# A change to a kernel

A Trainium2 kernel in Tile. Each change is traced through the code before it is run; then its result is given, and at the end why.

## The inputs

From the reference program:

~~~python
D_MODEL = 1024
BATCH = 1
SEQ = 1024
DEPTH = 1
HEAD_DIM = 64
RET_HEADS = 8
DSA_HEADS = 8
RET_WIDTH = RET_HEADS * HEAD_DIM
DSA_WIDTH = DSA_HEADS * HEAD_DIM
MIX_WIDTH = RET_WIDTH + DSA_WIDTH
IDX_HEADS = 8
IDX_DIM = 64
TOPK_MAX = 256
RET_CHUNK = 128
Q_BLOCK = 128
D_FF = 2816
CONV_WIDTH = 3
ROPE_THETA = 10000.0
EPS = 1e-6
IN_SIZES = (RET_WIDTH, RET_WIDTH, RET_WIDTH, RET_WIDTH,
            DSA_WIDTH, HEAD_DIM, HEAD_DIM,
            IDX_HEADS * IDX_DIM, IDX_DIM, IDX_HEADS)
IN_WIDTH = 4 * RET_WIDTH + DSA_WIDTH + 2 * HEAD_DIM + IDX_HEADS * IDX_DIM + IDX_DIM + IDX_HEADS
kernel_name = "hymba_retention_dsa_convglu_sandwich"
_drawn_inputs = setup_inputs
def setup_inputs(seed: int = 0) -> dict:
    key = jax.random.key(seed)
    ks = jax.random.split(key, 11)
    f32 = jnp.float32
    nrm = lambda k, shape, scale: jax.random.normal(k, shape, f32) * scale
    gain = lambda k: 1.0 + 0.02 * jax.random.normal(k, (DEPTH, D_MODEL), f32)
    return {
        "x": jax.random.normal(ks[0], (BATCH, SEQ, D_MODEL), f32),
        "mix_norm_pre": gain(ks[1]),
        "mix_norm_post": gain(ks[2]),
        "w_in": nrm(ks[3], (DEPTH, D_MODEL, IN_WIDTH), D_MODEL ** -0.5),
        "w_out": nrm(ks[4], (DEPTH, MIX_WIDTH, D_MODEL), MIX_WIDTH ** -0.5),
        "ffn_norm_pre": gain(ks[5]),
        "ffn_norm_post": gain(ks[6]),
        "w_up": nrm(ks[7], (DEPTH, D_MODEL, 2 * D_FF), D_MODEL ** -0.5),
        "conv_w": nrm(ks[8], (DEPTH, CONV_WIDTH, 2 * D_FF), CONV_WIDTH ** -0.5),
        "conv_b": nrm(ks[9], (DEPTH, 2 * D_FF), 0.01),
        "w_down": nrm(ks[10], (DEPTH, D_FF, D_MODEL), D_FF ** -0.5),
    }
def setup_inputs(seed=0):
    import zlib
    import numpy as np
    out = dict(_drawn_inputs(seed))
    spreads = {}
    factors = {'mix_norm_post': 3.387, 'ffn_norm_pre': 3.242, 'ffn_norm_post': 4.76, 'conv_b': 6.842}
    for name, (base, spread) in spreads.items():
        noise = np.random.default_rng([zlib.crc32(name.encode()), seed]).standard_normal(out[name].shape)
        drawn = base * np.exp(spread * noise) if base else spread * noise
        out[name] = __import__('jax').numpy.asarray(drawn.astype(out[name].dtype))
    for name, factor in factors.items():
        out[name] = (out[name] * factor).astype(out[name].dtype)
    return out
~~~

## The kernel

This version passes the check below. Parts that the changes do not touch are left out, as marked.

~~~python
import math
from contextlib import ExitStack
import numpy as np
import concourse.bass as bass
import concourse.tile as tile
from concourse import mybir
from concourse._compat import with_exitstack
import concourse._compat as _compat
def _warn_once_fixed(msg, *args, **kwargs):
    kwargs.pop("level", None)
_compat.warn_once_per_call_stack = _warn_once_fixed
_compat.log.warn_once_per_call_stack = _warn_once_fixed
# ... lines 13 to 23 left out
P = 128
S = 1024
D = 1024
T = S // P
K = D // P
HD = 64
FF = 2816
NFT = FF // P
NSTEP = NFT // 2
# ... lines 33 to 36 left out
MISC = 200
# ... lines 38 to 42 left out
def hybrid_layer(ctx: ExitStack, tc: tile.TileContext, io, out):
    nc = tc.nc
    pe, act, dve, pool, sp = nc.tensor, nc.scalar, nc.vector, nc.gpsimd, nc.sync
    glob = ctx.enter_context(tc.tile_pool(name="glob", bufs=1))
    wpool = ctx.enter_context(tc.tile_pool(name="wpool", bufs=NW))
    rpool = ctx.enter_context(tc.tile_pool(name="rpool", bufs=NRAW))
    psb = ctx.enter_context(tc.tile_pool(name="psb", bufs=2, space=PSUM))
    psm = ctx.enter_context(tc.tile_pool(name="psm", bufs=1, space=PSUM))
    pst = ctx.enter_context(tc.tile_pool(name="pst", bufs=2, space=PSUM))
    ctx.enter_context(tc.manual_schedule())
    def big_ps():
        return psb.tile([P, 1024], F32, name="big")
    def mm_ps(i):
        return psm.tile([P, 512], F32, name=("ma", "mb")[i % 2])
    def tr_ps():
        return pst.tile([P, 512], F32, name="tr")
    h_dram = tc.dram_tile([T, P, D], F32, name="h_scratch")
    BIG = glob.tile([P, T, 2, K, P], F32R, name="BIG")
# ... lines 61 to 64 left out
    ss = glob.tile([P, T], F32, name="ss")
    s3 = glob.tile([P, T, 3], F32, name="s3")
    rstd1 = glob.tile([P, T], F32, name="rstd1")
    ajunk = glob.tile([P, S], mybir.dt.uint8, name="ajunk")
# ... lines 69 to 73 left out
    def sumsq(src, acc):
        n = src.shape[-1]
        act.activation(ajunk[:, :n], src, AF.Square, accum_out=acc)
    def split(hi, lo, src, lo_eng):
        act.copy(hi, src)
        lo_eng.tensor_tensor(lo, src, hi.bitcast(F32), op=ALU.subtract)
    def flat(x):
        return x.rearrange("p a b -> p (a b)")
# ... lines 82 to 94 left out
    WM, WO, WF = 0, 6 * K, 8 * K
    wt, wraw = {}, {}
    st_ = {"dma": 0, "split": 0, "free": NW}
    def w_dma():
        while st_["dma"] < min(st_["split"] + NRAW, len(wlist)):
            i = st_["dma"]
            wraw[i] = rpool.tile([P, 512], F32, name="raw")
            sp.dma_start(wraw[i], wlist[i])
            st_["dma"] += 1
    def tick(n=1, eng=None):
        for _ in range(n):
            i = st_["split"]
            if i < min(st_["free"], len(wlist)):
                w = wpool.tile([P, 2, 512], F32R, name="w")
                split(w[:, 0], w[:, 1], wraw.pop(i), eng or pool)
                wt[i] = w
                st_["split"] += 1
            w_dma()
    def w_free(used):
        st_["free"] = max(st_["free"], used + NW)
    def w_need(n):
        while st_["split"] < n:
            assert st_["split"] < st_["free"]
            tick()
    def mm3(ps, lh, ll, rh, rl, start, stop):
# ... lines 120 to 133 stand in the diff
    VV = pa.tile([P, T, 192], F32R, name="VV")
    isc = pa.tile([P, off(T)], F32, name="isc")
    cmask = pa.tile([P, P], F32, name="cmask")
    cbias = pa.tile([P, 2 * P], F32, name="cbias")
# ... lines 138 to 142 left out
    proj_stack = att.enter_context(ExitStack())
    prope = proj_stack.enter_context(tc.tile_pool(name="rope", bufs=1, reuse_waits="tile"))
    ropeC = prope.tile([P, T, HD], F32, name="ropeC")
    ropeS = prope.tile([P, T, HD], F32, name="ropeS")
    def rope(eng, dst, tmp, src, t, h):
        cb = ropeC[:, t, None, :].to_broadcast([P, h, HD])
        sb = ropeS[:, t, None, :].to_broadcast([P, h, HD])
        eng.tensor_tensor(dst, src, cb, op=ALU.mult)
        eng.tensor_tensor(tmp[:, :, 0:32], src[:, :, 32:64], sb[:, :, 0:32], op=ALU.mult)
        eng.tensor_tensor(tmp[:, :, 32:64], src[:, :, 0:32], sb[:, :, 32:64], op=ALU.mult)
        eng.tensor_tensor(dst, dst, tmp, op=ALU.add)
    def head_T(st, qT, g):
        tr = tr_ps()
        for j in range(4):
            pe.transpose(tr[:, j * P:(j + 1) * P], flat(st[:, 4 * g + j]).bitcast(F32), ident)
        act.copy(flat(qT[:, 4 * g:4 * g + 4, :]), tr)
    def dots(big, qT, h, kk, N):
        for c in range(0, N, 512):
            e = min(c + 512, N)
            pe.matmul(big[:, c:e], qT[:, h, :], kk[:, 0, c:e], start=True, stop=False)
            pe.matmul(big[:, c:e], qT[:, h, :], kk[:, 1, c:e], start=False, stop=True)
    with ExitStack() as p1:
        pi = p1.enter_context(tc.tile_pool(name="ik", bufs=1, reuse_waits="tile"))
        ik = pi.tile([P, 2, S], F32R, name="ik")
        with ExitStack() as p0:
            pwm = p0.enter_context(tc.tile_pool(name="wmisc", bufs=1, reuse_waits="tile"))
            px = p0.enter_context(tc.tile_pool(name="xin", bufs=2, reuse_waits="tile"))
            px3 = p0.enter_context(tc.tile_pool(name="xin3", bufs=3, reuse_waits="tile"))
            pw = p0.enter_context(tc.tile_pool(name="miscw", bufs=2, reuse_waits="tile"))
            wm = pwm.tile([P, 2, K, MISC], F32R, name="wm")
            xs = {}
            def x_dma(t):
                xr = px.tile([P, K, P], F32, name="xr")
                sp.dma_start(xr, io["xT"][t].rearrange("p (k n) -> p k n", k=K))
# ... lines 177 to 194 stand in the diff
                mst[t] = (raw, rot)
# ... lines 196 to 205 stand in the diff
            def misc_T(t):
                st = mst.pop(t)
                tr = tr_ps()
                for j in range(4):
                    pe.transpose(tr[:, j * P:(j + 1) * P],
                                 st[:, j // 2, j % 2].rearrange("p a b -> p (a b)").bitcast(F32), ident)
                ts = slice(t * P, (t + 1) * P)
                tv = tr.rearrange("p (a b) -> p a b", a=4)
                act.copy(ik[:, :, ts], tv[:, 0:2])
                dve.tensor_copy(ak[:, :, ts], tv[:, 2:4])
            wr = []
            xs[0] = (px.tile([P, K, P], F32, name="xr"),)
            sp.dma_start(xs[0][0], io["xT"][0].rearrange("p (k n) -> p k n", k=K))
            for hf in range(2):
                wr.append(px3.tile([P, D], F32, name="xt")[:, :4 * MISC].rearrange("p (a b) -> p a b", a=4))
                act.dma_start(wr[hf], io["w_misc"][:, 4 * hf:4 * hf + 4, :])
            xt0 = px3.tile([P, D], F32, name="xt")
            sp.dma_start(xt0, io["x"][0:P, :])
            xs[0] += (xt0,)
            x_dma(1)
# ... lines 226 to 235 stand in the diff
                if t < T:
                    ps = mm_ps(t)
                    for k in range(K):
# ... lines 239 to 247 stand in the diff
                    misc_T(t - 2)
                if t >= 2:
                    tick()
            sp.dma_start(cmask, io["cmask"])
# ... lines 252 to 269 stand in the diff
            big = big_ps()
            dots(big, iqT[t], h, ik, N)
            rl = prl.tile([P, S], F32, name="rl")
            act.activation(rl[:, :N], big[:, :N], AF.Relu)
            if h == 0:
                dve.tensor_scalar(acc, rl[:, :N], iw[:, t, 0:1], None, op0=ALU.mult)
            else:
                dve.scalar_tensor_tensor(acc, rl[:, :N], iw[:, t, h:h + 1], acc, op0=ALU.mult, op1=ALU.add)
# ... lines 278 to 303 stand in the diff
    NU = 4 * T
    blocks = list(range(2, T))
    nb = len(blocks)
    with ExitStack() as p2:
        po = p2.enter_context(tc.tile_pool(name="ro", bufs=1, reuse_waits="tile"))
        junk = po.tile([P, S], mybir.dt.uint8, name="junk")
        ro = po.tile([P, T, 512], F32, name="ro")
# ... lines 311 to 316 stand in the diff
        causT = pr1.tile([P, P], F32, name="causT")
        for n, d in (("zet", zet), ("epsx", epsx), ("gC", gC), ("causT", causT)):
            sp.dma_start(d, io[n])
        qb = pr1.tile([P, 2, P], F32, name="qbd")
        dve.memset(qb, 0.0)
        def count(i, thr, op):
            t = blocks[i]
            N = P * (t + 1)
            dve.tensor_scalar(junk[:, :N], isc[:, off(t):off(t) + N], thr, None, op0=op, op1=ALU.add,
                              accum_out=cnt[:, i:i + 1])
        def search_begin(step):
            if step > 0:
                dve.tensor_scalar(cand[:, :nb], cur[:, :nb], 1 << (31 - step), None, op0=ALU.bitwise_xor)
        def search_count(step, i):
            count(i, 0.0 if step == 0 else cand[:, i:i + 1].bitcast(F32), ALU.is_ge)
        def search_end(step):
            if step == 0:
                dve.tensor_scalar(cur[:, :nb], cnt[:, :nb], float(TOPK), -1.0, op0=ALU.is_lt, op1=ALU.mult)
            else:
                dve.tensor_scalar(upd[:, :nb], cnt[:, :nb], float(TOPK), float(1 << (31 - step)),
                                  op0=ALU.is_ge, op1=ALU.mult)
                dve.tensor_tensor(cur[:, :nb], cur[:, :nb], upd[:, :nb], op=ALU.bitwise_xor)
        ru = {}
        rstate = {}
        def ret_evac(u, ps):
            c, t = divmod(u, T)
# ... lines 343 to 352 stand in the diff
            pool.tensor_tensor(kz, kz, zet[:, 2 * c:2 * c + 2, None].to_broadcast([P, 2, HD]),
                               op=ALU.mult)
            ru[u] = {"v": v, "rot": rot}
        def ret_T(u):
            d = ru[u]
            tr = tr_ps()
            pe.transpose(tr[:, 0:P], flat(d["rot"][:, 0:2, :]), ident)
            pe.transpose(tr[:, P:2 * P], flat(d["rot"][:, 2:4, :]), ident)
            qkT = pr.tile([P, 2, P], F32, name="qkT")
            act.copy(flat(qkT), tr[:, 0:256])
            act.copy(qb[0:64, 0, :], tr[0:64, 0:P])
            act.copy(qb[64:128, 1, :], tr[64:128, 0:P])
            d["qkT"] = qkT
        def ret_S(u):
            d = ru[u]
            sc = tr_ps()
            pe.matmul(sc[:, 0:256], d["qkT"][:, 1, :], flat(qb), start=True, stop=True)
            d["sc"] = sc
        def ret_mask(u):
            d = ru[u]
            sT = pr.tile([P, 2, P], F32, name="sT")
            for j in range(2):
                h = 2 * (u // T) + j
                dve.scalar_tensor_tensor(sT[:, j, :], d["sc"][:, j * P:(j + 1) * P], float(GC[h]) ** -1, causT,
                                         op0=ALU.mult, op1=ALU.mult)
            d["sT"] = sT
        def ret_O(u):
            c, t = divmod(u, T)
# ... lines 381 to 408 stand in the diff
            ru[u]["orr"] = orr
        def ret_N(u):
# ... lines 411 to 419 stand in the diff
            N = P * (t + 1)
            x = isc[:, off(t):off(t) + N]
            thr = cur[:, i:i + 1].bitcast(F32)
            eq = psel.tile([P, S], BF, name="eq")
            count(i, thr, ALU.is_gt)
            dve.tensor_scalar(cnt[:, i:i + 1], cnt[:, i:i + 1], -2.0, 2.0 * TOPK, op0=ALU.mult, op1=ALU.add)
            dve.tensor_scalar(eq[:, :N], x, thr, None, op0=ALU.is_equal)
            pre = psel.tile([P, S], F32, name="pre")
            dve.tensor_tensor_scan(pre[:, :N], eq[:, :N], eq[:, :N], 0.0, ALU.add, ALU.add)
            dve.scalar_tensor_tensor(eq[:, :N], pre[:, :N], cnt[:, i:i + 1], eq[:, :N], op0=ALU.is_le, op1=ALU.mult)
            dve.scalar_tensor_tensor(x, x, thr, eq[:, :N], op0=ALU.is_gt, op1=ALU.add)
            dve.tensor_scalar(x, x, 1.0, 1e30, op0=ALU.subtract, op1=ALU.mult)
# ... lines 432 to 497 stand in the diff
        act.copy(m0[:, t, :], ps)
        sumsq(ps, s3[:, t, 0:1])
    with ExitStack() as p3:
        pq = p3.enter_context(tc.tile_pool(name="aqw", bufs=2, reuse_waits="tile"))
        pp = p3.enter_context(tc.tile_pool(name="pp", bufs=5, reuse_waits="tile"))
        pt = p3.enter_context(tc.tile_pool(name="pt", bufs=2, reuse_waits="tile"))
        ps1 = p3.enter_context(tc.tile_pool(name="sacc", bufs=1, reuse_waits="tile"))
        qTs, units, sacc, sts = {}, [], {}, {}
# ... lines 506 to 515 stand in the diff
            for g in range(2):
                head_T(sts[b], qTs[b], g)
            del sts[b]
        def logits(i, j, d):
# ... lines 520 to 526 left out
            big = big_ps()
            dots(big, qTs[b], h0 + j, ak, N)
            z = pp.tile([P, S], F32, name="z")
            dve.tensor_tensor_reduce(z[:, :N], big[:, :N], bias, -0.125, 3e38, ALU.add, ALU.min,
                                     d["mx"][:, j:j + 1])
            d["z"].append(z)
# ... lines 533 to 560 left out
        def av(i, g, d):
# ... lines 562 to 564 left out
            if g == 0:
                d["av"] = mm_ps(1)
            o = d["av"][:, :n * P]
            for a, kt in enumerate(kts):
                vv = VV[:, kt, lo:lo + P]
                pe.matmul(o, vv, ph[:, a * n * P:(a + 1) * n * P], start=(kt == 0), stop=False)
                pe.matmul(o, vv, pl[:, a * n * P:(a + 1) * n * P], start=False, stop=(kt == b))
        def combine(i, d):
# ... lines 573 to 576 left out
            o = d["av"]
            c0 = (h0 % 4) * P
            a, e = (slice(0, 64), slice(64, 128)) if h0 < 4 else (slice(64, 128), slice(0, 64))
            sv = s[a, c0:c0 + n * P]
# ... lines 581 to 587 stand in the diff
            for _ in range(n):
                if mx_["t"] is None:
# ... lines 590 to 604 stand in the diff
        for i in range(len(units) + 1):
            d = {}
            new = i < len(units)
            if new:
                b, h0, n = units[i]
            ng = 0
            if prev is not None:
# ... lines 612 to 644 left out
            if new:
                norm(i, n - 2 if n == 4 else 1, d)
            AV(3)
            if new and n == 4:
# ... lines 649 to 655 stand in the diff
                    mixq.append(pb)
            if new and h0 + n == 8 and 2 <= b + 1 < T:
                prep_T(b + 1)
            prev = (i, d) if new else None
        mix_piece(100)
    att.close()
    with ExitStack() as p4:
        pm = p4.enter_context(tc.tile_pool(name="mix1", bufs=1, reuse_waits="tile"))
        pw = p4.enter_context(tc.tile_pool(name="mix2", bufs=2, reuse_waits="tile"))
        pn = p4.enter_context(tc.tile_pool(name="mix3", bufs=3, reuse_waits="tile"))
        gp = pm.tile([P, D], F32, name="gp")
        g2 = pm.tile([P, D], F32, name="g2")
        hns, xres = {}, {}
        def x_again(t):
            xres[t] = pw.tile([P, D], F32, name="xr")
# ... lines 671 to 675 left out
        def residual(t, ps):
            sumsq(ps, s3[:, t, 1:2])
            r = pn.tile([P, 2], F32, name="r")
            pool.tensor_tensor(r[:, 0:1], s3[:, t, 0:1], s3[:, t, 1:2], op=ALU.add)
            rsqrt_mean(r[:, 0:1], r[:, 0:1], 1, D)
            hh = pw.tile([P, D], F32, name="hh")
            dve.scalar_tensor_tensor(hh[:, 512:], ps, r[:, 0:1], gp[:, 512:], op0=ALU.mult, op1=ALU.mult)
            dve.scalar_tensor_tensor(hh[:, :512], m0[:, t, :], r[:, 0:1], gp[:, :512], op0=ALU.mult, op1=ALU.mult)
            pool.tensor_tensor(hh, hh, xres.pop(t), op=ALU.add)
            if t + 2 < T:
                x_again(t + 2)
            return r, hh
        def renorm(t, r, hh):
            sumsq(hh, s3[:, t, 2:3])
            act.dma_start(h_dram[t], hh)
            rsqrt_mean(r[:, 1:2], s3[:, t, 2:3], 1, D)
            hn = pn.tile([P, D], F32, name="hn")
            dve.scalar_tensor_tensor(hn, hh, r[:, 1:2], g2, op0=ALU.mult, op1=ALU.mult)
            hns[t] = hn
        def hn_T(t):
            hn = hns.pop(t)
            for g in range(2):
                tr = tr_ps()
                for j in range(4):
                    k = 4 * g + j
                    pe.transpose(tr[:, j * P:(j + 1) * P], hn[:, k * P:(k + 1) * P], ident)
# ... lines 702 to 718 stand in the diff
            for k in range(K):
                w = wt[base + k]
                ts = slice(4 * hf, 4 * hf + 4)
                mm3(big[:, hf * 512:(hf + 1) * 512], w[:, 0, m * P:(m + 1) * P], w[:, 1, m * P:(m + 1) * P],
                    BIG[:, ts, 0, k, :], BIG[:, ts, 1, k, :], k == 0, k == K - 1)
                if last and k > 0:
                    w_free(base + k)
# ... lines 726 to 732 stand in the diff
        hn_T(T - 1)
        for m in range(2):
            up_half(first[m], pos, m, 1, False)
    aqs.close()
    with ExitStack() as p5:
        pacc = p5.enter_context(tc.tile_pool(name="acc", bufs=1, reuse_waits="tile"))
        pg = p5.enter_context(tc.tile_pool(name="glu", bufs=4, reuse_waits="tile"))
        py = p5.enter_context(tc.tile_pool(name="y", bufs=4, reuse_waits="tile"))
# ... lines 741 to 743 left out
        def conv(big, ft):
            y = py.tile([P, S], F32, name="y")
            cp = convp[:, ft, :]
            act.activation(y, big, AF.Identity, bias=cp[:, 3:4], scale=cp[:, 2:3])
# ... lines 748 to 758 stand in the diff
            hres[t] = py.tile([P, D], F32, name="y")
            sp.dma_start(hres[t], h_dram[t])
        def finish(t):
            r = ss2[:, t, 0:1]
            pool.tensor_tensor(r, r, ss2[:, t, 1:2], op=ALU.add)
            rsqrt_mean(r, r, 1, D)
            for c in range(2):
                a = acc[:, t, c * 512:(c + 1) * 512]
# ... lines 767 to 775 stand in the diff
                        gl = glu[2 * s + f]
                        w = wt[base + 2 * f + c]
                        ts = slice(t * P, (t + 1) * P)
                        mm3(ps, gl[:, 0, ts], gl[:, 1, ts], w[:, 0], w[:, 1], f == 0, f == 1)
                    a = acc[:, t, c * 512:(c + 1) * 512]
                    if s == 0:
                        act.copy(a, ps)
                    else:
                        dve.tensor_tensor(a, ps, a, op=ALU.add)
                    if last:
                        sumsq(a, ss2[:, t, c:c + 1])
                    tick()
                if last:
# ... lines 789 to 791 left out
                        h_again(t + 2)
            w_free(base + 4)
            if last:
# ... lines 795 to 822 stand in the diff
        return _C
    f = np.float32
    inv = f(10000.0) ** (-np.arange(0, HD, 2, dtype=f) / f(HD))
    ang = np.arange(S, dtype=f)[:, None] * inv[None, :]
    c, s = np.cos(ang).astype(f), np.sin(ang).astype(f)
    C = np.concatenate([c, c], 1).reshape(T, P, HD).transpose(1, 0, 2)
    Sn = np.concatenate([-s, s], 1).reshape(T, P, HD).transpose(1, 0, 2)
    lg = np.log(1.0 - 2.0 ** (-5.0 - np.arange(8, dtype=np.float64)))
    pos = np.arange(P, dtype=np.float64)[:, None]
    xi = np.exp(lg[None] * (pos + 1.0))
    i = np.arange(P)
    gC = np.exp(lg * P)
    _C.update({
        "ident": np.eye(P, dtype=f), "ropeC": C, "ropeS": Sn,
        "zet": 0.125 * np.exp(lg[None] * (P - 1.0 - pos)),
# ... lines 838 to 846 left out
def kernel(x, mix_norm_pre, mix_norm_post, w_in, w_out, ffn_norm_pre, ffn_norm_post, w_up, conv_w, conv_b, w_down):
# ... lines 848 to 852 left out
    rq, rk, rv, rg, aq, ak, av, iq, ik, iw = [wi[:, a:b] for a, b in zip(o[:-1], o[1:])]
    chunks = [iq]
    for c in range(4):
        sl = slice(c * P, (c + 1) * P)
# ... lines 857 to 890 left out
~~~

## The check

Each version is built for the chip and then run in the instruction-level simulator with its race detector on. The run must end, and the outputs must be finite and agree with the reference within bounds. A version can fail by a data race, a semaphore race, a deadlock, NaN or inf, wrong values, a read of memory that it has not written, or a refusal by the build. The simulator fills memory that was never written with NaN and refuses most reads of bytes that still belong to an earlier tile. Tile gives a tile its slot at its first write; tiles of one tag take their slots in the order in which the code first writes them, while other ready work may be reordered; a deadlock over slots is found when the kernel is built.

## Change 1, to the kernel above

~~~diff
--- before.py
+++ after.py
@@ -120,14 +120,18 @@
         pe.matmul(ps, lh, rh, start=start, stop=False)
         pe.matmul(ps, lh, rl, start=False, stop=False)
         pe.matmul(ps, ll, rh, start=False, stop=stop)
-    def token_rows(ps, t, base, last, k0, k1):
-        w_need(base + k1)
-        for k in range(k0, k1):
-            w = wt[base + k]
-            mm3(ps, BIG[:, t, 0, k, :], BIG[:, t, 1, k, :], w[:, 0], w[:, 1], k == 0, k == K - 1)
-            if last and k > 0:
-                w_free(base + k)
-                tick()
+    def rows(ps, t, base, k):
+        w_need(base + k + 1)
+        w = wt[base + k]
+        mm3(ps, BIG[:, t, 0, k, :], BIG[:, t, 1, k, :], w[:, 0], w[:, 1], k == 0, k == K - 1)
+    def pair_rows(pp, t0, base, k, last):
+        for j in range(2):
+            rows(pp[j], t0 + j, base, k)
+        if last:
+            w_free(base + k + 1)
+    def big_pair():
+        big = big_ps()
+        return big[:, :512], big[:, 512:]
     att = ctx.enter_context(ExitStack())
     pa = att.enter_context(tc.tile_pool(name="att", bufs=1, reuse_waits="tile"))
     ak = pa.tile([P, 2, S], F32R, name="ak")
@@ -177,18 +181,29 @@
                 xt = px3.tile([P, D], F32, name="xt")
                 sp.dma_start(xt, io["x"][t * P:(t + 1) * P, :])
                 xs[t] = (xr, xt)
-            def x_proc(t):
-                xr, xt = xs.pop(t)
+            def x_scale(t):
+                xr = xs[t][0]
                 for hf in range(2):
                     ks = slice(4 * hf, 4 * hf + 4)
                     dve.tensor_tensor(xr[:, ks], xr[:, ks], g1[:, ks, None].to_broadcast([P, 4, P]), op=ALU.mult)
-                    split(BIG[:, t, 0, ks, :], BIG[:, t, 1, ks, :], xr[:, ks], dve)
-                sumsq(xt, ss[:, t:t + 1])
+            def x_hi(t):
+                xr = xs[t][0]
+                for hf in range(2):
+                    ks = slice(4 * hf, 4 * hf + 4)
+                    act.copy(BIG[:, t, 0, ks, :], xr[:, ks])
+            def x_lo(t):
+                xr = xs[t][0]
+                for hf in range(2):
+                    ks = slice(4 * hf, 4 * hf + 4)
+                    dve.tensor_tensor(BIG[:, t, 1, ks, :], xr[:, ks], BIG[:, t, 0, ks, :].bitcast(F32),
+                                      op=ALU.subtract)
+            def x_stat(t):
+                sumsq(xs.pop(t)[1], ss[:, t:t + 1])
                 rsqrt_mean(rstd1[:, t:t + 1], ss[:, t:t + 1], 1, D)
             mst = {}
             def misc_evac(t, ps):
                 raw = pw.tile([P, 256], F32, name="mr")
-                act.mul(raw[:, :MISC], ps[:, :MISC], rstd1[:, t:t + 1])
+                dve.tensor_scalar(raw[:, :MISC], ps[:, :MISC], rstd1[:, t:t + 1], None, op0=ALU.mult)
                 rot = pw.tile([P, 2, HD], F32, name="mrot")
                 tmp = pw.tile([P, 2, HD], F32, name="mtmp")
                 rope(pool, rot, tmp, raw[:, :128].rearrange("p (a b) -> p a b", a=2), t, 2)
@@ -196,10 +211,11 @@
             def misc_split(t):
                 raw, rot = mst[t]
                 st = pw.tile([P, 2, 2, 2, HD], F32R, name="mst")
-                for d in range(2):
-                    split(st[:, :, 0, d, :], st[:, :, 1, d, :], rot, dve)
-                for d in (0, 128):
-                    act.copy(VV[:, t, d:d + 64], raw[:, 128:192])
+                rb = rot[:, :, None, :].to_broadcast([P, 2, 2, HD])
+                act.copy(st[:, :, 0], rb)
+                dve.tensor_tensor(st[:, :, 1], rb, st[:, :, 0].bitcast(F32), op=ALU.subtract)
+                vb = VV[:, t].rearrange("p (a b) -> p a b", a=3)
+                act.copy(vb[:, 0:3:2], raw[:, None, 128:192].to_broadcast([P, 2, HD]))
                 dve.tensor_tensor(VV[:, t, 64:128], raw[:, 128:192], VV[:, t, 0:64].bitcast(F32), op=ALU.subtract)
                 dve.tensor_scalar(iw[:, t, :], raw[:, 192:200], ISW, None, op0=ALU.mult)
                 mst[t] = st
@@ -226,10 +242,17 @@
             sp.dma_start(ropeC, io["ropeC"])
             sp.dma_start(ropeS, io["ropeS"])
             sp.dma_start(ident, io["ident"])
-            split(wm[:, 0, 0:4], wm[:, 1, 0:4], wr[0], pool)
-            x_proc(0)
-            split(wm[:, 0, 4:8], wm[:, 1, 4:8], wr[1], pool)
+            x_scale(0)
+            for hf in range(2):
+                act.copy(wm[:, 0, 4 * hf:4 * hf + 4], wr[hf])
+                pool.tensor_tensor(wm[:, 1, 4 * hf:4 * hf + 4], wr[hf], wm[:, 0, 4 * hf:4 * hf + 4].bitcast(F32),
+                                   op=ALU.subtract)
+                ks = slice(4 * hf, 4 * hf + 4)
+                act.copy(BIG[:, 0, 0, ks, :], xs[0][0][:, ks])
+            x_lo(0)
+            x_stat(0)
             w_dma()
+            x_scale(1)
             for t in range(T + 2):
                 if t + 2 < T:
                     x_dma(t + 2)
@@ -239,9 +262,13 @@
                         mm3(ps[:, :MISC], BIG[:, t, 0, k, :], BIG[:, t, 1, k, :], wm[:, 0, k], wm[:, 1, k],
                             k == 0, k == K - 1)
                 if t + 1 < T:
-                    x_proc(t + 1)
+                    x_hi(t + 1)
+                    x_lo(t + 1)
+                    x_stat(t + 1)
                 if 0 <= t - 1 < T:
                     misc_split(t - 1)
+                if t + 2 < T:
+                    x_scale(t + 2)
                 if t < T:
                     misc_evac(t, ps)
                 if 0 <= t - 2:
@@ -252,18 +279,21 @@
             sp.dma_start(cbias, io["cbias"])
         pw = p1.enter_context(tc.tile_pool(name="iqw", bufs=2, reuse_waits="tile"))
         prl = p1.enter_context(tc.tile_pool(name="relu", bufs=3, reuse_waits="tile"))
-        iqT = {}
+        iqT, ist = {}, {}
         def iq_evac(t, ps):
             raw = pw.tile([P, 8, HD], F32, name="pr")
             act.mul(flat(raw), ps, rstd1[:, t:t + 1])
             rot = pw.tile([P, 8, HD], F32, name="rot")
             tmp = pw.tile([P, 8, HD], F32, name="tmp")
-            rope(pool, rot, tmp, raw, t, 8)
-            return rot
-        def iq_split(rot):
+            rope(dve, rot, tmp, raw, t, 8)
             st = pw.tile([P, 8, 2, HD], F32R, name="st")
             split(st[:, :, 0, :], st[:, :, 1, :], rot, dve)
-            return st
+            ist[t] = st
+        def iq_T(t):
+            iqT[t] = pw.tile([P, 8, P], F32R, name="qT")
+            st = ist.pop(t)
+            for g in range(2):
+                head_T(st, iqT[t], g)
         def iscore_head(t, h):
             N = P * (t + 1)
             acc = isc[:, off(t):off(t) + N]
@@ -278,26 +308,30 @@
             if h == 7:
                 dg = isc[:, off(t) + N - P:off(t) + N]
                 dve.tensor_tensor(dg, dg, cmask, op=ALU.min)
-        ist = {}
-        for t in range(2, T + 2):
-            if t < T:
-                ps = mm_ps(t)
+        head_start = None
+        for t0 in range(2, T + 4, 2):
+            if t0 < T:
+                pp = mm_ps(0), mm_ps(1)
+            elif t0 == T:
+                pp = head_start = mm_ps(0), mm_ps(1)
             for k in range(K):
-                if t < T:
-                    token_rows(ps, t, WM, t == T - 1, k, k + 1)
-                if t - 2 in iqT:
-                    iscore_head(t - 2, k)
-                if t - 1 in ist:
-                    if k == 5:
-                        ist[t - 1] = iq_split(ist[t - 1])
-                        iqT[t - 1] = pw.tile([P, 8, P], F32R, name="qT")
-                    if k >= 6:
-                        head_T(ist[t - 1], iqT[t - 1], k - 6)
-                if t < T and k % 2:
+                if t0 < T:
+                    pair_rows(pp, t0, WM, k, t0 == T - 2)
+                elif t0 == T:
+                    pair_rows(pp, 0, WM + K, k, False)
+                if t0 > 2 and t0 - 2 < T and k in (3, 5):
+                    iq_T(t0 - 2 + (k > 3))
+                if k < 4 and t0 - 3 in iqT:
+                    iscore_head(t0 - 3, 2 * k)
+                    iscore_head(t0 - 3, 2 * k + 1)
+                if k >= 4 and t0 - 2 in iqT:
+                    iscore_head(t0 - 2, 2 * k - 8)
+                    iscore_head(t0 - 2, 2 * k - 7)
+                if k in (2, 4, 6, 7):
                     tick()
-            if t < T:
-                ist[t] = iq_evac(t, ps)
-        w_free(WM + K)
+            if t0 < T:
+                iq_evac(t0, pp[0])
+                iq_evac(t0 + 1, pp[1])
     aqs = ctx.enter_context(ExitStack())
     paq = aqs.enter_context(tc.tile_pool(name="aq", bufs=1, side="right", reuse_waits="tile"))
     aq = paq.tile([P, T, 512], F32, name="aq")
@@ -311,6 +345,7 @@
         p2r = p2.enter_context(ExitStack())
         pr1 = p2r.enter_context(tc.tile_pool(name="ret1", bufs=1, reuse_waits="tile"))
         pr = p2r.enter_context(tc.tile_pool(name="ret", bufs=2, reuse_waits="tile"))
+        pr4 = p2r.enter_context(tc.tile_pool(name="ret4", bufs=4, reuse_waits="tile"))
         zet = pr1.tile([P, 8], F32, name="zet")
         epsx = pr1.tile([P, 8], F32, name="epsx")
         gC = pr1.tile([P, 4], F32, name="gC")
@@ -343,10 +378,10 @@
             rs = rstd1[:, t:t + 1]
             qk = pr1.tile([P, 4, HD], F32, name="qk")
             act.mul(flat(qk), ps[:, 0:256], rs)
-            v = pr.tile([P, 2, HD], F32, name="v")
+            v = pr4.tile([P, 2, HD], F32, name="v")
             act.mul(flat(v), ps[:, 256:384], rs)
             act.activation(ro[:, t, 2 * c * HD:(2 * c + 2) * HD], ps[:, 384:512], AF.Silu, scale=rs)
-            rot = pr.tile([P, 4, HD], F32, name="rrot")
+            rot = pr4.tile([P, 4, HD], F32, name="rrot")
             tmp = pr1.tile([P, 4, HD], F32, name="rtmp")
             rope(pool, rot, tmp, qk, t, 4)
             kz = rot[:, 2:4, :]
@@ -381,28 +416,29 @@
             d = ru[u]
             v, kz = d["v"], d["rot"][:, 2:4, :]
             if t == 0:
-                rstate["R"] = pr.tile([P, P], F32, name="R")
+                rstate["R"] = pr1.tile([P, P], F32, name="R")
                 dve.memset(rstate["R"], 0.0)
             R = rstate["R"]
-            big = d["big"] = big_ps()
-            pe.matmul(big[:, 0:P], d["qkT"][:, 0, :], R, start=True, stop=False)
+            o = d["o"] = mm_ps(u)
+            pe.matmul(o[:, 0:P], d["qkT"][:, 0, :], R, start=True, stop=False)
             for j in range(2):
-                pe.matmul(big[:, j * HD:(j + 1) * HD], d["sT"][:, j, :], v[:, j, :], start=False, stop=(j == 1))
+                pe.matmul(o[:, j * HD:(j + 1) * HD], d["sT"][:, j, :], v[:, j, :], start=False, stop=(j == 1))
             if t < T - 1:
-                pe.matmul(big[:, 512:512 + P], flat(kz), flat(v), start=True, stop=True)
+                d["s"] = tr_ps()
+                pe.matmul(d["s"][:, 0:P], flat(kz), flat(v), start=True, stop=True)
             osq = pr.tile([P, 2], F32, name="osq")
             for j in range(2):
-                act.activation(ajunk[:, :HD], big[:, j * HD:(j + 1) * HD], AF.Square, scale=0.125,
+                act.activation(ajunk[:, :HD], o[:, j * HD:(j + 1) * HD], AF.Square, scale=0.125,
                                accum_out=osq[:, j:j + 1])
             d["osq"] = osq
         def ret_R(u):
             c, t = divmod(u, T)
             if t < T - 1:
-                R, big = rstate["R"], ru[u]["big"]
+                R, s = rstate["R"], ru[u]["s"]
                 for j in range(2):
                     sl = slice(j * HD, (j + 1) * HD)
                     dve.scalar_tensor_tensor(R[sl, sl], R[sl, sl], gC[sl, c:c + 1],
-                                             big[sl, 512 + j * HD:512 + (j + 1) * HD], op0=ALU.mult, op1=ALU.add)
+                                             s[sl, sl], op0=ALU.mult, op1=ALU.add)
             orr = pr.tile([P, 2], F32, name="orr")
             pool.tensor_tensor(orr, ru[u]["osq"], epsx[:, 2 * c:2 * c + 2], op=ALU.add)
             pool.tensor_tensor(orr, orr, nhalf[:, :2], op=ALU.pow)
@@ -411,9 +447,9 @@
             c, t = divmod(u, T)
             d = ru.pop(u)
             o = ro[:, t, 2 * c * HD:(2 * c + 2) * HD]
-            on = pr.tile([P, 2, HD], F32, name="on")
+            on = pr1.tile([P, 2, HD], F32, name="on")
             for j in range(2):
-                act.mul(on[:, j], d["big"][:, j * HD:(j + 1) * HD], d["orr"][:, j:j + 1])
+                act.mul(on[:, j], d["o"][:, j * HD:(j + 1) * HD], d["orr"][:, j:j + 1])
             pool.tensor_tensor(o, o, flat(on), op=ALU.mult)
         def select(i):
             t = blocks[i]
@@ -432,66 +468,96 @@
         def aq_evac(t, ps):
             raw = po.tile([P, 8, HD], F32, name="aqr")
             act.mul(flat(raw), ps, rstd1[:, t:t + 1])
-            tmp = po.tile([P, 8, HD], F32, name="aqt")
-            rope(pool, aq[:, t, :].rearrange("p (a b) -> p a b", a=8), tmp, raw, t, 8)
+            tmp = po.tile([P, 4, HD], F32, name="aqt")
+            dst = aq[:, t, :].rearrange("p (a b) -> p a b", a=8)
+            for g in (0, 4):
+                rope(pool, dst[:, g:g + 4], tmp, raw[:, g:g + 4], t, 4)
         def ret_out(t):
             tr = tr_ps()
             for j in range(4):
                 pe.transpose(tr[:, j * P:(j + 1) * P], ro[:, t, j * P:(j + 1) * P], ident)
             split(flat(BIG[:, t, 0, 0:4, :]), flat(BIG[:, t, 1, 0:4, :]), tr, dve)
         psel = None
-        for u in range(NU + T + 1):
-            if u == NU + 2:
+        NP = NU // 2
+        for i in range(NP + T // 2 + 1):
+            if i == NP + 2:
                 p2r.close()
                 psel = p2.enter_context(tc.tile_pool(name="sel", bufs=1, reuse_waits="tile"))
-            live = u < NU + T
+            ret, live = i < NP, i < NP + T // 2
+            c, t0 = divmod(2 * i, T)
+            base = WM + K + c * K
             if live:
-                ps = mm_ps(u)
-                base, t = (WM + K + (u // T) * K, u % T) if u < NU else (WM + 5 * K, u - NU)
-            def piece(a, b):
-                if live:
-                    token_rows(ps, t, base, t == T - 1, a, b)
-            two, one = 0 <= u - 2 < NU, 0 <= u - 1 < NU
-            srch = u < NU
-            if srch:
-                search_begin(u)
-                search_count(u, 0)
-                search_count(u, 1)
-            piece(0, 2)
+                pp = head_start if i == 0 else big_pair()
+            A2, A = 2 * i - 4, 2 * i - 2
+            two, one = 0 <= A2 < NU, 0 <= A < NU
+            def piece(k):
+                if live and i > 0:
+                    pair_rows(pp, t0, base, k, t0 == T - 2)
+            def counts(step, *ix):
+                if ret:
+                    for x in ix:
+                        search_count(step, x)
+            s0, s1 = 2 * i, 2 * i + 1
+            piece(0)
+            if ret:
+                search_begin(s0)
+            counts(s0, 0, 1)
             if two:
-                ret_O(u - 2)
-                ret_R(u - 2)
-            if srch:
-                search_count(u, 2)
+                ret_O(A2)
+            piece(1)
+            counts(s0, 2)
+            if two:
+                ret_R(A2)
+            piece(2)
             tick()
-            piece(2, 5)
+            counts(s0, 3)
+            if two:
+                ret_O(A2 + 1)
+                ret_N(A2)
+            piece(3)
+            counts(s0, 4)
+            if two:
+                ret_R(A2 + 1)
             if one:
-                ret_T(u - 1)
+                ret_T(A)
+            piece(4)
+            tick()
+            counts(s0, 5)
+            if ret:
+                search_end(s0)
+                search_begin(s1)
+            if one:
+                ret_S(A)
+                ret_mask(A)
             if two:
-                ret_N(u - 2)
-            if srch:
-                search_count(u, 3)
-                search_count(u, 4)
-            piece(5, 7)
+                ret_N(A2 + 1)
+            counts(s1, 0, 1)
+            piece(5)
             if one:
-                ret_S(u - 1)
-                ret_mask(u - 1)
-            if u > NU + 2:
-                for tt in ([0, 1] if u == NU + 3 else []) + [u - 1 - NU]:
-                    ret_out(tt)
-            if srch:
-                search_count(u, 5)
-                search_end(u)
-            piece(7, 8)
+                ret_T(A + 1)
+            if i > NP:
+                ret_out(2 * (i - NP) - 2)
+            piece(6)
             tick()
-            if u < NU:
-                ret_evac(u, ps)
+            counts(s1, 2, 3)
+            if one:
+                ret_S(A + 1)
+                ret_mask(A + 1)
+            if i > NP:
+                ret_out(2 * (i - NP) - 1)
+            piece(7)
+            tick()
+            counts(s1, 4, 5)
+            if ret:
+                search_end(s1)
+                ret_evac(2 * i, pp[0])
+                ret_evac(2 * i + 1, pp[1])
             elif live:
-                aq_evac(t, ps)
-            if t == T - 1:
-                w_free(base + K)
-            if psel is not None and u - NU - 2 < nb:
-                select(u - NU - 2)
+                aq_evac(t0, pp[0])
+                aq_evac(t0 + 1, pp[1])
+            if psel is not None:
+                for x in range(3 * (i - NP - 2), min(3 * (i - NP - 1), nb)):
+                    select(x)
     proj_stack.close()
     m0 = aq
     def mix0_done(t, ps):
@@ -506,10 +572,10 @@
         for b in range(T):
             n = 4 if b < 2 else 2
             units += [(b, h0, n) for h0 in range(0, 8, n)]
-        def prep_split(b):
+        def prep_split(b, eng):
             st = pp.tile([P, S], F32, name="z")
             st = st.bitcast(F32R).rearrange("p (a c d) -> p a c d", a=8, c=2)
-            split(st[:, :, 0, :], st[:, :, 1, :], aq[:, b, :].rearrange("p (a c) -> p a c", a=8), pool)
+            split(st[:, :, 0, :], st[:, :, 1, :], aq[:, b, :].rearrange("p (a c) -> p a c", a=8), eng)
             sts[b] = st
         def prep_T(b):
             qTs[b] = pq.tile([P, 8, P], F32R, name="aqT")
@@ -581,7 +647,7 @@
             act.copy(sv, o[e, :n * P])
             dve.tensor_tensor(sv, o[a, :n * P], sv, op=ALU.add)
             if h0 + n == 8:
-                split(flat(BIG[:, b, 0, 4:8, :]), flat(BIG[:, b, 1, 4:8, :]), s, pool)
+                split(flat(BIG[:, b, 0, 4:8, :]), flat(BIG[:, b, 1, 4:8, :]), s, dve if b == T - 1 else pool)
         mixq = []
         mx_ = {"t": None, "k": 0}
         def mix_piece(n):
@@ -590,15 +656,18 @@
                     if not mixq:
                         return
                     mx_["t"], mx_["k"] = mixq.pop(0), 0
-                    mx_["ps"] = mm_ps(0)
+                    mx_["ps"] = mm_ps(0 if mx_["t"] < T - 1 else 1)
                 k, t = mx_["k"], mx_["t"]
-                token_rows(mx_["ps"], t, WO, t == T - 1, k, k + 1)
+                rows(mx_["ps"], t, WO, k)
+                if t == T - 1:
+                    w_free(WO + k + 1)
+                    tick()
                 mx_["k"] += 1
                 if mx_["k"] == K:
                     mix0_done(t, mx_["ps"])
                     mx_["t"] = None
-        prep_split(0)
-        prep_split(1)
+        prep_split(0, dve)
+        prep_split(1, dve)
         prep_T(0)
         prep_T(1)
         prev = None
@@ -649,7 +718,7 @@
                 expo(i, 3, d)
                 norm(i, 3, d)
             if new and h0 == (4 if n == 4 else 2) and 2 <= b + 1 < T:
-                prep_split(b + 1)
+                prep_split(b + 1, pool)
             if prev is not None:
                 combine(pi_, pd)
                 if ph0 + pn == 8:
@@ -702,17 +771,25 @@
                 split(flat(BIG[:, t, 0, 4 * g:4 * g + 4, :]), flat(BIG[:, t, 1, 4 * g:4 * g + 4, :]), tr, dve)
         x_again(1)
         rr = {}
-        for t in range(T):
-            ps = mm_ps(t)
-            token_rows(ps, t, WO + K, t == T - 1, 0, 4)
-            if t >= 1:
-                renorm(t - 1, *rr.pop(t - 1))
-            if t >= 2:
-                hn_T(t - 2)
-            token_rows(ps, t, WO + K, t == T - 1, 4, 8)
-            tick()
-            rr[t] = residual(t, ps)
-        w_free(WO + 2 * K)
+        for i in range(T // 2 + 1):
+            t0 = 2 * i
+            live = t0 < T
+            if live:
+                pp = big_pair()
+                for k in range(K):
+                    pair_rows(pp, t0, WO + K, k, t0 == T - 2)
+                    if k == 1 and t0 - 3 in hns:
+                        hn_T(t0 - 3)
+                    if k == 3 and i > 0:
+                        renorm(t0 - 2, *rr.pop(t0 - 2))
+                    if k == 5 and i > 0:
+                        renorm(t0 - 1, *rr.pop(t0 - 1))
+                    if k == 6 and i > 0:
+                        hn_T(t0 - 2)
+                    if k in (2, 4, 6, 7):
+                        tick(1, dve if k == 4 else pool)
+                for j in range(2):
+                    rr[t0 + j] = residual(t0 + j, pp[j])
         pos = WF
         def up_half(big, base, m, hf, last):
             w_need(base + K)
@@ -726,7 +803,9 @@
                 if k % 2:
                     tick()
         first = [big_ps(), big_ps()]
+        hn_T(T - 3)
         up_half(first[0], pos, 0, 0, False)
+        renorm(T - 2, *rr.pop(T - 2))
         renorm(T - 1, *rr.pop(T - 1))
         hn_T(T - 2)
         up_half(first[1], pos, 1, 0, False)
@@ -748,11 +827,11 @@
             dve.scalar_tensor_tensor(y[:, 1:], big[:, :S - 1], cp[:, 1:2], y[:, 1:], op0=ALU.mult, op1=ALU.add)
             dve.scalar_tensor_tensor(y[:, 2:], big[:, :S - 2], cp[:, 0:1], y[:, 2:], op0=ALU.mult, op1=ALU.add)
             return y
-        def gate(yg, yu, ft):
-            act.activation(yg, yg, AF.Silu)
+        def gate(yg, yu):
             dve.tensor_tensor(yg, yg, yu, op=ALU.mult)
+        def gate_split(yg, ft):
             gl = pg.tile([P, 2, S], F32R, name="gl")
-            split(gl[:, 0, :], gl[:, 1, :], yg, dve)
+            split(gl[:, 0, :], gl[:, 1, :], yg, pool)
             glu[ft] = gl
         hres = {}
         def h_again(t):
@@ -767,9 +846,11 @@
                 dve.scalar_tensor_tensor(a, a, r, gfb[:, c * 512:(c + 1) * 512], op0=ALU.mult, op1=ALU.mult)
                 (dve if t == T - 1 and c else pool).tensor_tensor(a, a, hres[t][:, c * 512:(c + 1) * 512], op=ALU.add)
                 sp.dma_start(out[t * P:(t + 1) * P, c * 512:(c + 1) * 512], a)
-        def down(s, base, last):
+        def down(s, base, last, work):
             w_need(base + 4)
             for t in range(T):
+                if work and t >= 1:
+                    work.pop(0)()
                 for c in range(2):
                     ps = mm_ps(t) if c == 0 else tr_ps()
                     for f in range(2):
@@ -795,28 +876,37 @@
                 finish(T - 1)
         for s in range(NSTEP):
             base = pos
+            work = []
             for pair in range(2):
                 if s == 0 and pair == 0:
                     bigs = first
+                    yg = conv(bigs[0], 0)
                 else:
-                    bigs = [big_ps(), big_ps()]
-                    for hf in range(2):
-                        up_half(bigs[0], base, 2 * pair, hf, False)
-                    for hf in range(2):
-                        up_half(bigs[1], base, 2 * pair + 1, hf, pair == 1 and hf == 1)
-                yg = conv(bigs[0], 4 * s + 2 * pair)
+                    bigs = []
+                    for m in range(2):
+                        bigs.append(big_ps())
+                        for hf in range(2):
+                            up_half(bigs[m], base, 2 * pair + m, hf, pair == 1 and m == 1 and hf == 1)
+                            if work:
+                                work.pop(0)()
+                        if m == 0:
+                            yg = conv(bigs[0], 4 * s + 2 * pair)
+                act.activation(yg, yg, AF.Silu)
                 yu = conv(bigs[1], 4 * s + 2 * pair + 1)
-                gate(yg, yu, 2 * s + pair)
+                work += [lambda yg=yg, yu=yu: gate(yg, yu),
+                         lambda yg=yg, ft=2 * s + pair: gate_split(yg, ft)]
             w_free(base + K)
             pos += K
             if s > 0:
-                down(s - 1, pos, False)
+                down(s - 1, pos, False, work)
                 pos += 4
+            while work:
+                work.pop(0)()
         gfb = py.tile([P, D], F32, name="y")
         sp.dma_start(gfb, io["gffn"].partition_broadcast(P))
         h_again(0)
         h_again(1)
-        down(NSTEP - 1, pos, True)
+        down(NSTEP - 1, pos, True, [])
 _C = {}
 def _consts():
     if _C:
~~~

### Trace

1. The diff in order:
 - `token_rows` becomes `rows`/`pair_rows` (two tokens per weight tile, `w_free(base + k + 1)`), plus `big_pair` (the two 512-column halves of one `big` tile).
 - `x_proc` becomes `x_scale/x_hi/x_lo/x_stat`; `misc_evac` moves to DVE; `misc_split` uses broadcast copies.
 - The start-up order of the `wm` split changes.
 - The iq loop runs in pairs, with `head_start` on `ma`/`mb`.
 - Retention: `pr4`; `R` and `on` move to `pr1`; outputs go to `mm_ps(u)` and the state sum to `tr_ps()`; the loop is paired and `aqt` is halved.
 - `prep_split(b, eng)`, the `combine` engine, and `mix_piece` on `mb` for the last token.
 - The output projection is paired, and the renorm/hn_T order changes.
 - GLU: `gate_split` and a deferred `work` list.

2. Weights. `WM = 0`, `WO = 48`, `WF = 64`. The old code needed 8 tiles with nothing freed, so NW is at least 8. iq: at t0=6, k=7, `w_free(8)` gives free = 8+NW. Head start needs up to 16, which is met. Retention c=0 frees to 16 at i=3; c=1 (i=4) needs 24 ≤ 16+NW. c=3 frees to 40; aq (i=16..19, base 40) frees to 48. The mix frees to 56, p4 to 64, and up needs 72. The assert in `w_need` holds. Each free follows both tokens' matmuls, so no refill is coded ahead of a reader.

3. x pipeline. `x_scale(0)` and `x_scale(1)` are explicit; trip t scales t+2 after `x_dma(t + 2)`, covering 2..7. `x_hi(t + 1)` runs one trip after its scale. Slot of `xr`: `x_dma(2)` at t=0 takes xr(0), whose readers `act.copy(BIG[:, 0, 0...` and `x_lo(0)` stand above it. At t=3, `x_dma(5)` takes xr(3), read at t=2. `xs.pop` is in `x_stat`, the last user.

4. Can `x_dma(1)` block? Its `xt` is the fourth tile of a three-slot tag, taking wr[0]'s slot, and is coded before wr[0]'s readers. Those are `act.copy(wm[:, 0, ...])` for hf=0, now ahead of any ACT copy of BIG, and the pool subtract. Neither needs `xt`(1) or a later SP transfer, only the ACT-issued load. No cycle forms. wr[1]'s copy follows the BIG copy of xr(0), which waits on `x_scale(0)`; that needs xr(0), queued before. The load of `g1` is left out, and its use there existed through the old `x_proc(0)`.

5. `misc_split` shapes. `st` is [P,2,2,2,64], so `st[:, :, 0]` is [P,2,2,64], matching `rb`. `rb` has three free dimensions with a zero step. Is that legal in DVE `tensor_tensor`? The Trainium skill's DVE scalar-operand page describes the `tensor_tensor` layout as three 3-D patterns, and the SBUF page keeps the partition count out of the step pairs, so three fit. `vb[:, 0:3:2]` selects columns 0..63 and 128..191, the same places as before; the lo part then reads 0:64. `misc_evac` reads PSUM through a single tensor input with an SBUF [P,1] scalar, which is allowed.

6. iq loop, t0 = 2,4,6,8,10. t0=4: `iq_T(2)` at k=3, `iq_T(3)` at k=5, scores for 2 in k=4..7. t0=6: scores 3 in k=0..3, `iq_T(4)` at k=3 taking qT(2)'s slot (scores 2 finished at t0=4), scores 4 from k=4, `iq_T(5)` taking qT(3)'s slot, finished at k=3. t0=8: scores 5 and 6. t0=10: scores 7; `t0 - 2 < T` is false. All eight heads of blocks 2..7 are made. `st` has two slots; both are popped before the next `iq_evac`.

7. `head_start` holds `ma` and `mb` from t0=8. Does anything rewrite them before evacuation? t0=10 allocates none, i=0 skips `piece`, and `ret_evac(0)`/`ret_evac(1)` read them at its end. The first `mm_ps(u)` is in `ret_O` at i=2. Nothing intervenes.

8. Accumulation groups. The PSUM page says a first matmul clears written bits over its 2 KiB bank. The halves of `big_pair` are separate 2 KiB banks, as are `ma` and `mb`, so interleaved tokens do not clear each other. In `ret_O` the one `start=True` covers columns 0:128 of `o`; the two halves then accumulate. The state sum sits in its own `tr` bank.

9. Retention slots. `tr`: s(A2) is read by `ret_R(A2)` before the next `tr`; s(A2+1) by its `ret_R` before `ret_T(A)`; sc is read by `ret_mask` before `ret_T(A + 1)`. Two slots suffice. `v`/`rrot`: at the end of trip i, units 2i-2..2i+1 live, four for four slots. `qkT` and `sT`: A reuses A2's slots after `ret_O(A2)`. `qb`: `ret_S(A)` precedes `ret_T(A + 1)`. `R`, now single: `ret_R(A2)` precedes `ret_O(A2 + 1)`; a new `R` at t=0 follows the previous trip's last reader. `s[sl, sl]` equals the old offset region.

10. Ends of that loop. Search steps 0..31 run in i=0..15, six counts each. Last retention unit 31 ends at i=17; `p2r.close()` is at i=18. `select` takes 0,1,2 at i=18 and 3,4,5 at i=19. `ret_out` at i=17 overwrites BIG tokens 0,1 after aq read them at i=16; i=20 does 6,7. `ro` for them was complete at i=17.

11. Space in p2. `v`/`rrot` grow by 3072 bytes, `R` and `on` shrink by 512 each, `aqt` by 1024: net +1024 per partition. NW and NRAW are left out, so no total can be formed.

12. Name `pp` is reused: a tuple in p1/p2, then the pool in p3, then a tuple in p4. `prep_split` and `logits` are called only in p3. The mix for token 7 on `mb` starts after `combine` has read the last `d["av"]`, since 7 joins `mixq` only then.

13. p4. `hh` has two slots: residual writes t0, t0+1; the next trip renorms both at k=3 and 5 before new residuals. hn_T covers 0; 1,2; 3,4; then 5, 6, 7 outside. Does `up_half` for tokens 0..3 have them? Yes, 3 is done at t0=6, k=1. The hf=1 halves follow `hn_T(T - 1)`. `hn_T(t)` overwrites BIG only after t's rows.

14. GLU. At pair 1, two `up_half` calls of m=0 pop gate and gate_split, before `conv` makes the third `y`; at most four `y` are live. `down(s - 1)` pops at t=1 and t=2, or the `while` drains at s=0. `glu[2s+1]` takes glu[2s-3]'s slot, read in `down(s - 2)`. Lambdas bind `yg`, `yu`, `ft` as defaults. Pool reads only SBUF there.

15. Forecast: no printed line shows a fault. The riskiest new access is the long-lived `head_start` pair, closed by the `ret_evac` calls at i=0 ahead of the first `mm_ps(u)` at i=2. The residual doubt is the 1 KiB growth against an unseen total and unseen lines.

Verdict before the run: it passes the check (chance of passing: 85 in 100).

### Result

The version passed the check.

## Why change 1 passed

A near version deadlocked:

~~~text
DeadlockException: Deadlock detected!
Tile raw_1806 (needed by I-1807, InstDMACopy from kernel.py::102) is waiting for a slot of tag 'raw' (without tag= or offset=, a tile's tag is its name) of pool 'rpool' (bufs=3); all of that tag's slots are held by raw_1270, raw_1332, raw_1360.
Tile ma_1653 (needed by I-1654, InstMatmult from kernel.py::423) is waiting for a slot of tag 'ma' (without tag= or offset=, a tile's tag is its name) of pool 'psm' (bufs=1); all of that tag's slots are held by ma_1625.
If the tiles on a line above must be live at the same time, raise bufs= for their tag or give some of them another tag.
  line 977, in kernel: with tile.TileContext(nc) as tc:
~~~

From that version to this one:

~~~diff
--- before.py
+++ after.py
@@ -420,10 +420,10 @@
                 dve.memset(rstate["R"], 0.0)
             R = rstate["R"]
-            o = d["o"] = mm_ps(0)
+            o = d["o"] = mm_ps(u)
             pe.matmul(o[:, 0:P], d["qkT"][:, 0, :], R, start=True, stop=False)
             for j in range(2):
                 pe.matmul(o[:, j * HD:(j + 1) * HD], d["sT"][:, j, :], v[:, j, :], start=False, stop=(j == 1))
             if t < T - 1:
-                d["s"] = mm_ps(1)
+                d["s"] = tr_ps()
                 pe.matmul(d["s"][:, 0:P], flat(kz), flat(v), start=True, stop=True)
             osq = pr.tile([P, 2], F32, name="osq")
~~~

The easiest place to break was the lifetime of `d["o"]`, a PSUM tile from `psm` with `bufs=1`. Each two-live trip codes `ret_O(A2)`, `ret_R(A2)`, `ret_O(A2 + 1)`, `ret_N(A2)`, `ret_R(A2 + 1)` and later `ret_N(A2 + 1)`. The last reader of the first unit's `o` is `act.mul(on[:, j], d["o"]...` in `ret_N(A2)`, coded after the second unit's matmul.

With `mm_ps(0)` both units take tag `ma`. The message shows it: `ma_1653`, needed by the matmul I-1654, waits while `ma_1625` holds the only slot. The line it blames is, by the hunk's position, the matmul into `o[:, 0:P]`. The ACT Square over the second `o` stands before the `act.mul` that would release the first, and `tc.manual_schedule()` keeps ACT in code order, so a cycle closes. The `raw` wait is likely its consequence, the splits that release those slots standing behind it.

`o = d["o"] = mm_ps(u)` puts even A2 in `ma` and odd A2 + 1 in `mb`; each is released by its `ret_N` before the next trip's `ret_O`. `d["s"] = tr_ps()` keeps the state sum off `mb`; each `s` is read by its `ret_R` before another `tr` tile is made. The slot rule comes from the message.

On a chip. No chip run of this version is shown, and a pass in the simulator leaves that open.

The trace in hindsight. The forecast was right. But the deciding check is absent: step 9 tests the slots of `tr`, `v`, `rrot`, `qkT`, `sT`, `qb` and `R`, not that of `o`, whose `ret_N(A2)` read is coded after `ret_O(A2 + 1)`. Steps 7 and 8 touch `ma` and `mb` only for `head_start` and the accumulation groups, and step 15 names `head_start` as the riskiest access, where the near version broke on `o`. Step 9's check of `s` in the `tr` slots does cover the second changed line. Step 11 left open 1024 bytes against an unseen total, and step 4 leaned on an unprinted load of `g1`; the pass settles both for this version under the checker.

To carry over. When a loop is regrouped so that two units share a trip, list for each single-slot PSUM tag the last read of the first unit's tile and the first write of the second's; if the write is coded first, look for an engine kept in code order (here by `tc.manual_schedule()`) that holds work waiting on that write ahead of that read, as ACT does here; where there is one, give the two different tags or slots, or code the read earlier.
